# A change to a kernel

A Trainium2 kernel in Tile. Each change is traced through the code before it is run; then its result is given, and at the end why.

## The inputs

From the reference program:

~~~python
D_MODEL = 1024
BATCH = 1
SEQ = 512
DEPTH = 1
CHUNK = 64
Q_BLOCK = 128
N_HEADS_A = 4
HEAD_DIM_A = 128
D_QK_A = 2 * N_HEADS_A * HEAD_DIM_A
D_V_A = 2 * N_HEADS_A * HEAD_DIM_A
D_CONV = D_MODEL
CONV_WIDTH = 3
N_BUCKETS = 32
MAX_DISTANCE = 128
N_GROUPS = 4
EXPERTS_PER_GROUP = 8
N_EXPERTS = N_GROUPS * EXPERTS_PER_GROUP
TOP_K = 2
D_EXPERT = 512
MOE_BLOCK = 512
LN_EPS = 1e-5
RMS_EPS = 1e-6
DEEPNORM_ALPHA = (2.0 * DEPTH) ** 0.25
DEEPNORM_BETA = (8.0 * DEPTH) ** -0.25
N_IN = 2 * D_QK_A + D_V_A + 3 * D_CONV + 2 * D_MODEL
SPLITS = (D_QK_A, 2 * D_QK_A, 2 * D_QK_A + D_V_A,
          2 * D_QK_A + D_V_A + D_CONV, 2 * D_QK_A + D_V_A + 2 * D_CONV,
          2 * D_QK_A + D_V_A + 3 * D_CONV, 2 * D_QK_A + D_V_A + 3 * D_CONV + D_MODEL)
kernel_name = 'hybrid_diffattn_shortconv_hiermoe_deepnorm'
~~~

The reference program's inputs, by name, type and shape:

~~~text
x: float32 [1, 512, 1024]
ln_in_g: float32 [1024]
ln_in_b: float32 [1024]
w_in: float32 [1, 1024, 8192]
b_gate: float32 [1, 2, 1024]
lambda_q: float32 [1, 2, 128]
lambda_k: float32 [1, 2, 128]
subln_g: float32 [1, 256]
rel_bias: float32 [32, 4]
conv_w: float32 [1, 3, 1, 1024]
w_a_proj: float32 [1, 1024, 1024]
w_b_proj: float32 [1, 1024, 1024]
w_o: float32 [1, 1024, 1024]
ln1_g: float32 [1, 1024]
ln1_b: float32 [1, 1024]
w_group: float32 [1, 1024, 4]
b_group: float32 [1, 4]
w_sub: float32 [1, 4, 1024, 8]
b_sub: float32 [1, 4, 8]
w_gate_e: float32 [1, 32, 1024, 512]
w_up_e: float32 [1, 32, 1024, 512]
w_down_e: float32 [1, 32, 512, 1024]
ln2_g: float32 [1, 1024]
ln2_b: float32 [1, 1024]
~~~

## The kernel

This version passes the check below. Parts that the changes do not touch are left out, as marked.

~~~python
from contextlib import ExitStack
import numpy as np
import concourse.bass as bass
import concourse.tile as tile
from concourse import mybir
from concourse._compat import with_exitstack
from concourse.masks import make_identity
F32 = mybir.dt.float32
F32R = mybir.dt.float32r
BF = mybir.dt.bfloat16
I32 = mybir.dt.int32
AF = mybir.ActivationFunctionType
OP = mybir.AluOpType
AX = mybir.AxisListType
PE, ACT, DVE = mybir.EngineType.PE, mybir.EngineType.Activation, mybir.EngineType.DVE
PSUM = bass.MemoryType.PSUM
DRAM = bass.MemoryType.DRAM
S, D = 512, 1024
NT = S // 128
KC = D // 128
H = 4
NE, DE = 32, 512
ALPHA = 2.0 ** 0.25
LAM_INIT = 0.8 - 0.6
SCALE = 128.0 ** -0.5
NEG = -1e30
NPAGE = 22
NDIFF = 640
EARLY = 2
NP = NE // 2
AHEAD = 14
@with_exitstack
def block(ctx: ExitStack, tc, a, out, dump=None, stop=None):
    nc = tc.nc
    ctx.enter_context(tc.manual_schedule())
    pages = ctx.enter_context(tc.tile_pool(name="pages", bufs=NPAGE))
    small = ctx.enter_context(tc.tile_pool(name="small", bufs=1))
    dram = ctx.enter_context(tc.tile_pool(name="dram", bufs=1, space=DRAM))
    mix = ExitStack()
    work = mix.enter_context(tc.tile_pool(name="work", bufs=2))
    def page(name, shape=(128, 2048), dt=F32):
        return pages.tile(list(shape), dt, name=name, tag="pg")
    class Late:
        def __init__(self, name, dt):
            self.name, self.dt, self.pages = name, dt, {}
        def at(self, k):
            i = k // 4
            if i not in self.pages:
                self.pages[i] = page(f"{self.name}{i}", (128, 4, S), self.dt)
            return self.pages[i][:, k % 4, :]
    def rows_of(w):
        return w.rearrange("(k p) c -> p k c", p=128)
    def rsqrt_steps(dst, src, eps, scale, name):
        v = work.tile([128, 1], F32, name=name + "_v")
        i = work.tile([128, 1], I32, name=name + "_i")
        t = work.tile([128, 1], F32, name=name + "_t")
        y = i.bitcast(F32)
        nc.vector.tensor_scalar(v, src, scale, eps, op0=OP.mult, op1=OP.add)
# ... lines 59 to 71 left out
        yield
    def together(*gens, until=None):
        gens = list(gens)
        while gens and (until is None or until in gens):
            gens = [g for g in gens if next(g, "end") != "end"]
        return gens
    HALF = (slice(0, 512), slice(512, 1024))
    def norm_stats(t):
        st = work.tile([128, 4, 6], F32, name="ln_st")
        for i in range(2):
            nc.vector.bn_stats(st[:, i], t[:, HALF[i]])
        return st[:, 0:2]
    def norm_steps(st):
        mv = work.tile([128, 2], F32, name="ln_mv")
        rs = work.tile([128, 1], F32, name="ln_rs")
        nc.vector.bn_aggr(mv, st)
        yield mv, rs
        yield from rsqrt_steps(rs, mv[:, 1:2], 1e-5, 1.0, "ln")
    def normalize(t, mv, rs, g, b):
        for h in HALF:
            nc.vector.scalar_tensor_tensor(t[:, h], t[:, h], mv[:, 0:1], g[:, h], op0=OP.subtract, op1=OP.mult)
            nc.vector.scalar_tensor_tensor(t[:, h], t[:, h], rs, b[:, h], op0=OP.mult, op1=OP.add)
    def layer_norm(t, g, b, st, lead, *others):
        steps = norm_steps(st)
        mv, rs = next(steps)
        for _ in range(lead):
            next(steps)
        rest = together(steps, *others, until=steps)
        normalize(t, mv, rs, g, b)
        together(*rest)
    U = [page(f"u{i}", (128, 2, D)) for i in range(2)]
# ... lines 103 to 105 left out
    early = mix.enter_context(tc.tile_pool(name="early", bufs=1))
    relb = early.tile([32, H], F32, name="relb")
# ... lines 108 to 118 left out
    ident = small.tile([128, 128], F32, name="ident")
    make_identity(nc, ident)
    ones = small.tile([128, 128], F32, name="ones")
    nc.gpsimd.memset(ones, 1.0)
    class Unit:
        def __init__(self, src, name):
            self.src, self.name = src, name
        def load(self):
            self.raw = page("raw_" + self.name, (128, KC, 256))
            nc.sync.dma_start(self.raw, self.src)
        def split(self, eng=nc.vector, first=nc.vector):
            self.hi = page("hi_" + self.name, (128, KC, 256), F32R)
            self.lo = page("lo_" + self.name, (128, KC, 256), F32R)
            for k, eng in ((slice(0, 4), first), (slice(4, 8), eng)):
                nc.scalar.copy(self.hi[:, k], self.raw[:, k])
                eng.tensor_sub(self.lo[:, k], self.raw[:, k], self.hi[:, k].bitcast(F32))
    def win_unit(col):
        return Unit(w_in[:, :, col:col + 256], f"in{col}")
    units = [win_unit(2048 + 256 * j) for j in range(4)]
# ... lines 138 to 141 left out
    wa, wb, wo = rows_of(a["w_a_proj"][0]), rows_of(a["w_b_proj"][0]), rows_of(a["w_o"][0])
# ... lines 143 to 152 left out
    NU = len(units)
    state = {"load": 0, "split": 0}
    def prep(load_to, split_to, *engs):
        while state["load"] < min(load_to, NU):
            units[state["load"]].load()
            state["load"] += 1
        while state["split"] < min(split_to, NU):
            units[state["split"]].split(*engs)
            state["split"] += 1
    class Experts:
        def __init__(self):
            self.free, self.next, self.tiles = 0, 0, {}
            two = "(h g s) (p k) f -> s h p g k f"
            self.g, self.u = (a[n][0].rearrange(two, h=2, g=2, k=KC) for n in ("w_gate_e", "w_up_e"))
            self.d = a["w_down_e"][0].rearrange("(h g s) (j p) c -> s h p j g c", h=2, g=2, p=128)
            self.order = [(i, kind, n) for i in range(NP)
                          for kind, n in [(c, n) for n in range(4) for c in "gu"] + [("d", n) for n in range(4)]]
        def load(self, more=0):
            self.free += more
            while self.free and self.next < len(self.order):
                i, kind, n = self.order[self.next]
                src = getattr(self, kind)[i // 2, i % 2]
                if kind == "d":
                    t = page(f"w{kind}{i}_{n}", (128, 2, D))
                    nc.sync.dma_start(t, src[:, n])
                else:
                    t = page(f"w{kind}{i}_{n}", (128, 2, 2, DE))
                    nc.sync.dma_start(t, src[:, :, 2 * n:2 * n + 2])
                self.tiles[i, kind, n] = t
                self.next += 1
                self.free -= 1
        view = staticmethod(lambda ap: ap.rearrange("p (s g) -> p g s", g=4))
    experts = Experts()
    att = mix.enter_context(tc.tile_pool(name="att", bufs=2))
    ps_mm = mix.enter_context(tc.tile_pool(name="ps_mm", bufs=3, space=PSUM))
    ps_lg = mix.enter_context(tc.tile_pool(name="ps_lg", bufs=2, space=PSUM))
    ps_tp = mix.enter_context(tc.tile_pool(name="ps_tp", bufs=2, space=PSUM))
    ps_pv = mix.enter_context(tc.tile_pool(name="ps_pv", bufs=1, space=PSUM))
# ... lines 191 to 194 left out
    UTH = [page(f"uth{i}", (128, 4, S), F32R) for i in range(2)]
    UTL = [page(f"utl{i}", (128, 4, S), F32R) for i in range(2)]
    uth = lambda k: UTH[k // 4][:, k % 4, :]
    utl = lambda k: UTL[k // 4][:, k % 4, :]
    def transpose_split(src, dst_h, dst_l, tt):
        for i in range(2):
            ps = ps_tp.tile([128, 512], F32, name="tp")
            for k in range(4):
                nc.tensor.transpose(ps[:, k * 128:(k + 1) * 128],
                                    src[:, (i * 4 + k) * 128:(i * 4 + k + 1) * 128], ident)
            psv = ps.rearrange("p (k t) -> p k t", k=4)
            o = dst_h[i][:, :, tt * 128:(tt + 1) * 128]
            nc.scalar.copy(o, psv)
            nc.vector.tensor_sub(dst_l[i][:, :, tt * 128:(tt + 1) * 128], psv, o.bitcast(F32))
    V = [page(f"v{i}", (128, 2, D)) for i in range(2)]
    def tok_group(unit, lh, ll, tt, dst):
        ps = ps_mm.tile([128, 512], F32, name="mm")
        o = ps[:, 0:256]
        sl = slice(tt * 128, (tt + 1) * 128)
        for k in range(KC):
            nc.tensor.matmul(o, lh(k)[:, sl], unit.hi[:, k], start=(k == 0), stop=False)
            nc.tensor.matmul(o, ll(k)[:, sl], unit.hi[:, k], start=False, stop=False)
            nc.tensor.matmul(o, lh(k)[:, sl], unit.lo[:, k], start=False, stop=(k == KC - 1))
        dst(o)
    def v_group(j, tt):
        tok_group(units[j], uth, utl, tt,
                  lambda o: nc.vector.tensor_copy(V[tt // 2][:, tt % 2, j * 256:(j + 1) * 256], o))
    def normalize_apart(t, mv, rs, g, b):
        nb = work.tile([128, 1], F32, name="ln_nb")
        nc.vector.scalar_tensor_tensor(nb, mv[:, 0:1], -1.0, rs, op0=OP.mult, op1=OP.mult)
        for h in HALF:
            nc.scalar.activation(t[:, h], t[:, h], AF.Identity, scale=rs, bias=nb)
            nc.gpsimd.tensor_mul(t[:, h], t[:, h], g[:, h])
        yield
        for h in HALF:
            nc.vector.tensor_add(t[:, h], t[:, h], b[:, h])
    moments = {}
    def input_steps(tt):
        steps = norm_steps(norm_stats(u(tt)))
        moments[tt] = next(steps)
        yield
        yield from steps
    def apart(tt):
        return normalize_apart(u(tt), *moments[tt], g_in, b_in)
    biases = [page(f"bias{i}", (128, 2, 1024)) for i in range(2)]
    def bias_tile(h):
        for c in (slice(0, 512), slice(512, 640)):
            ps = ps_lg.tile([128, 512], F32, name="lg")
            o = ps[:, 0:c.stop - c.start]
            nc.tensor.matmul(o, relb_b[:, h], onehot[:, c])
            nc.scalar.copy(biases[h // 2][:, h % 2, c], o)
    def skew_bias(h):
        scr = dram.tile([128, NDIFF + 1], F32, name=f"scr{h}")
        nc.sync.dma_start(scr[:, 0:NDIFF], biases[h // 2][:, h % 2, 0:NDIFF])
        skew = scr.rearrange("p c -> (p c)")[127:127 + 128 * NDIFF].rearrange("(p c) -> p c", c=NDIFF)
        nc.sync.dma_start(BT[:, h], skew[:, 0:512])
        nc.gpsimd.memset(BT[0:64, h, 448:512], NEG)
# ... lines 252 to 291 left out
    wr = early.tile([128, KC, 36], F32, name="wr")
    rbias = early.tile([128, 36], F32, name="rbias")
    rrow = early.tile([1, 36], F32, name="rrow")
# ... lines 295 to 302 left out
    lam2 = early.tile([1, 4], F32, name="lam2")
# ... lines 304 to 309 left out
    pcol = early.tile([128, 42], F32, name="pcol")
    ps = ps_tp.tile([128, 512], F32, name="tp")
# ... lines 312 to 314 left out
    nlam = early.tile([128, 1], F32, name="nlam")
    ps = ps_tp.tile([128, 512], F32, name="tp")
    nc.tensor.matmul(ps[:, 0:1], ones[0:1, :], lam2[:, 3:4])
    nc.vector.tensor_copy(nlam, ps[:, 0:1])
    ps = ps_tp.tile([128, 512], F32, name="tp")
    nc.tensor.matmul(ps[:, 0:36], ones[0:1, :], rrow)
    nc.vector.tensor_copy(rbias, ps[:, 0:36])
    PV = ps_pv.tile([128, 2, 256], F32, name="pv")
    qk = {}
    NEXT = object()
    OTH, OTL = Late("oth", F32R), Late("otl", F32R)
    oth, otl = OTH.at, OTL.at
    def attention(h, qb):
        t = qk[h]
        W = (qb + 1) * 128
        P = att.tile([128, 2, 512], F32, name="p", bufs=3)
        lg = [ps_lg.tile([128, 512], F32, name="lg") for _ in range(2)]
        sm = work.tile([128, 8], F32, name="sm", bufs=6)
# ... lines 333 to 350 left out
        ps = ps_tp.tile([128, 512], F32, name="tp")
        for kt in range(qb + 1):
            nc.tensor.transpose(ps[:, kt * 128:(kt + 1) * 128], P[:, 0, kt * 128:(kt + 1) * 128], ident)
        pt = att.tile([128, 512], F32, name="pt")
# ... lines 355 to 361 left out
        o = att.tile([128, 2, 256], F32, name="o")
# ... lines 363 to 367 left out
        ps = ps_tp.tile([128, 512], F32, name="tp")
        sl = slice(qb * 128, (qb + 1) * 128)
# ... lines 370 to 382 left out
        def __init__(self):
            self.todo, self.run = [], []
        def step(self):
            if self.todo:
                self.run.append(attention(*self.todo.pop(0)))
            going, self.run = self.run, []
            while going:
                for g in list(going):
                    s = next(g, "end")
                    if s is not None:
                        going.remove(g)
                        if s is NEXT:
                            self.run.append(g)
    behind = Behind()
    def col_group(unit, c, xh, xl, dst):
        ps = ps_mm.tile([128, 512], F32, name="mm")
        sl = slice(c * 128, (c + 1) * 128)
        for k in range(KC):
            nc.tensor.matmul(ps, unit.hi[:, k, sl], xh(k), start=(k == 0), stop=False)
            nc.tensor.matmul(ps, unit.hi[:, k, sl], xl(k), start=False, stop=False)
            nc.tensor.matmul(ps, unit.lo[:, k, sl], xh(k), start=False, stop=(k == KC - 1))
        dst(ps)
    prep(6, 3)
    BT = page("bias_t", (128, H, 512))
    for tt in range(NT):
# ... lines 408 to 412 left out
    for tt in range(NT):
# ... lines 414 to 419 left out
        for kind in range(2):
# ... lines 421 to 433 left out
    M = Late("m", F32)
# ... lines 435 to 456 left out
    iota1 = small.tile([128, 128], F32, name="iota1")
    nc.gpsimd.iota(iota1, pattern=[[1, 128]], base=1, channel_multiplier=0,
                   allow_small_or_imprecise_dtypes=True)
    desc = small.tile([128, NE], F32, name="desc")
    nc.gpsimd.iota(desc, pattern=[[-1, NE]], base=NE, channel_multiplier=0,
                   allow_small_or_imprecise_dtypes=True)
    tri = early.tile([128, 128], BF, name="tri")
    onesb = early.tile([128, 128], BF, name="onesb")
# ... lines 465 to 467 left out
    row1 = small.tile([128, 1], F32, name="row1")
    nc.gpsimd.iota(row1, pattern=[[0, 1]], base=1, channel_multiplier=1,
                   allow_small_or_imprecise_dtypes=True)
    pairs = small.tile([NP, NP], BF, name="pairs")
    nc.gpsimd.tensor_copy(pairs, ident[0:NP, 0:NP])
    expert_no = small.tile([128, NE], F32, name="expert_no")
    nc.gpsimd.iota(expert_no, pattern=[[1, 8], [8, 4]], base=0, channel_multiplier=0,
                   allow_small_or_imprecise_dtypes=True)
    XH, XL = [], []
    part = lambda t, tt: t[tt // 2][:, tt % 2, :]
    RK = small.tile([128, NT, NE], F32, name="rk")
    G = small.tile([128, NT, NE], F32, name="g")
    GP = small.tile([128, NT, NP], F32, name="gp")
    POS = small.tile([128, NT, NP], F32, name="pos")
    POST = small.tile([NP, S], BF, name="post")
    MEM = early.tile([128, NT, NE], BF, name="mem")
    CNT = small.tile([128, NE], F32, name="cnt")
    CAP = small.tile([128, NE], F32, name="cap")
    SEL = small.tile([1, NP], I32, name="sel")
    czh, czl = Late("czh", F32R).at, Late("czl", F32R).at
    for j in range(4):
        T = page(f"conv{j}", (128, 4, S))
        def after_cc(c, o):
            nc.scalar.copy(T[:, c], o)
        def after_ch(c, o):
            k = 2 * j + c
            z, y = T[:, c], T[:, 2 + c]
            tap = lambda i: pcol[:, 16 + 8 * i + k:17 + 8 * i + k]
            nc.vector.tensor_mul(z, o, z)
            nc.scalar.activation(y, z, AF.Identity, scale=tap(2))
            nc.vector.scalar_tensor_tensor(y[:, 1:], z[:, :S - 1], tap(1), y[:, 1:],
                                           op0=OP.mult, op1=OP.add)
            nc.vector.scalar_tensor_tensor(y[:, 2:], z[:, :S - 2], tap(0), y[:, 2:],
                                           op0=OP.mult, op1=OP.add)
        def after_cb(c, o):
            k = 2 * j + c
            y = T[:, 2 + c]
            nc.vector.tensor_mul(y, o, y)
            nc.scalar.copy(czh(k), y)
            nc.vector.tensor_sub(czl(k), y, czh(k).bitcast(F32))
# ... lines 508 to 514 left out
    SB = Late("sb", F32)
# ... lines 516 to 531 left out
            def after_yb(o):
                nc.vector.tensor_mul(sb(k), o, sb(k))
                (nc.vector if k == KC - 1 else nc.gpsimd).tensor_add(m(k), m(k), sb(k))
                nc.scalar.copy(mth(k), m(k))
                nc.vector.tensor_sub(mtl(k), m(k), mth(k).bitcast(F32))
# ... lines 537 to 544 left out
    def o_group(j, tt):
        dst = u(tt)[:, j * 256:(j + 1) * 256]
        if j == 0:
            stats[tt] = work.tile([128, 4, 6], F32, name="ln_st")
        def to(o):
            nc.vector.scalar_tensor_tensor(dst, dst, ALPHA, o, op0=OP.mult, op1=OP.add)
            nc.vector.bn_stats(stats[tt][:, j], dst)
        tok_group(units[ui + j], mth, mtl, tt, to)
    rows, gates = {}, {}
    def turn_x(tt):
# ... lines 555 to 558 left out
        xt = att.tile([128, KC, 128], F32, name="xt", tag="p", bufs=3)
        for i in range(2):
            ps = ps_tp.tile([128, 512], F32, name="tp")
# ... lines 562 to 566 left out
    def parts_x(tt):
        x2 = u(tt)
        xk = x2.rearrange("t (p k) -> t k p", k=KC)
        h, l = (part(t, tt).rearrange("t (k p) -> t k p", k=KC) for t in (XH, XL))
        nc.scalar.copy(h, xk)
        nc.gpsimd.tensor_sub(l, xk, h.bitcast(F32))
        nc.gpsimd.tensor_scalar(x2, x2, ALPHA, None, op0=OP.mult)
    def logits(tt):
        xt = rows[tt]
        ps = ps_pv.tile([128, 256], F32, name="pv")
        for k in range(KC):
            nc.tensor.matmul(ps[:, 0:36], xt[:, k, :], wr[:, k, :], start=(k == 0), stop=(k == KC - 1))
        rows[tt] = ps[:, 0:36]
    grouped = lambda ap: ap.rearrange("p (g s) -> p g s", g=4)
    def gate_steps(tt):
        L = work.tile([128, 36], F32, name="L", bufs=1)
        nc.vector.tensor_add(L, rows.pop(tt), rbias)
        yield
        w = work.tile([128, 16], F32, name="rw")
        col = lambda i: w[:, i:i + 1]
        t4 = work.tile([128, 4], F32, name="t4", bufs=1)
        no = work.tile([128, 4], F32, name="no", bufs=1)
        ms = work.tile([128, NE], F32, name="ms", bufs=1)
        ky = work.tile([128, NE], F32, name="ky", bufs=1)
        oh = [work.tile([128, NE], F32, name=f"oh{i}") for i in range(2)]
# ... lines 592 to 598 left out
        nc.vector.reduce_max(col(3), no, axis=AX.X)
# ... lines 600 to 618 left out
    def rank(tt):
        mem = MEM[:, tt, :]
        rk = ps_tp.tile([128, 512], F32, name="tp")
        for i in range(tt):
            nc.tensor.matmul(rk[:, 0:NE], onesb, MEM[:, i, :], start=(i == 0), stop=False)
        nc.tensor.matmul(rk[:, 0:NE], tri, mem, start=(tt == 0), stop=True)
        nc.vector.scalar_tensor_tensor(experts.view(RK[:, tt, :]), grouped(rk[:, 0:NE]), 1.0, grouped(mem),
                                       op0=OP.add, op1=OP.mult)
    of_pair = lambda ap: ap.rearrange("p t (i j) -> p t i j", j=2)
    def positions():
        A, B = of_pair(RK)[:, :, :, 0], of_pair(RK)[:, :, :, 1]
        ta, tb, tc_, td = (work.tile([128, NT, NP], F32, name=f"pos{i}", bufs=1) for i in range(4))
# ... lines 631 to 642 left out
    def counts():
        ct = ps_tp.tile([128, 512], F32, name="tp")
        for i in range(NT):
            nc.tensor.matmul(ct[:, 0:NE], onesb, MEM[:, i, :], start=(i == 0), stop=(i == NT - 1))
        nc.vector.tensor_copy(experts.view(CNT), grouped(ct[:, 0:NE]))
        nc.gpsimd.memset(CAP[:, 0::2], 64.0)
        nc.vector.tensor_scalar(CAP[:, 1::2], CNT[:, 0::2], 32.5, 32.0, op0=OP.is_lt, op1=OP.mult)
        nc.vector.tensor_scalar(CAP[:, 1::2], CAP[:, 1::2], 64.0, None, op0=OP.add)
        nc.vector.tensor_scalar(SEL, CNT[0:1, 0::2], 32.5, None, op0=OP.is_lt)
    def ratio(tt):
        w, _ = gates[tt]
        nc.scalar.activation(w[:, 9:10], w[:, 8:9], AF.Exp)
    def weight_steps(tt):
        w, oh = gates.pop(tt)
        col = lambda i: w[:, i:i + 1]
        g = experts.view(G[:, tt, :])
        nc.vector.scalar_tensor_tensor(col(10), col(9), 1.0, col(2), op0=OP.add, op1=OP.mult)
# ... lines 660 to 666 left out
        yield
    def slots(dst, j, tt):
        nc.vector.tensor_tensor(dst, iota1.unsqueeze(1).to_broadcast([128, 2, 128]),
                                POS[:, tt, 2 * j:2 * j + 2].unsqueeze(2).to_broadcast([128, 2, 128]),
                                op=OP.is_equal)
# ... lines 672 to 674 left out
    for tt in range(NT):
# ... lines 676 to 717 left out
    work = ctx.enter_context(tc.tile_pool(name="late", bufs=2))
    mw = ctx.enter_context(tc.tile_pool(name="mw", bufs=2))
    ps_y = ctx.enter_context(tc.tile_pool(name="ps_y", bufs=1, space=PSUM))
    ps_x = ctx.enter_context(tc.tile_pool(name="ps_x", bufs=4, space=PSUM))
    ps_gu = ctx.enter_context(tc.tile_pool(name="ps_gu", bufs=1, space=PSUM))
    GU = [ps_gu.tile([128, DE], F32, name=f"gu{i}") for i in range(2)]
    Y = [ps_y.tile([128, 512], F32, name=f"y{i}") for i in range(2)]
    bank = lambda: ps_x.tile([128, 512], F32, name="x")
    disp, weight = {}, {}
    def dispatch(j):
        S_ = mw.tile([128, NT, 2, 128], F32R, name="S", bufs=1)
        for tt in range(NT):
            slots(S_[:, tt], j, tt)
        XG = page(f"xg{j}", (128, KC, 256))
        disp[j] = XG
        yield
        for k in range(KC):
            if k % 2 == 0:
                ps = bank()
            o = ps[:, (k % 2) * 256:(k % 2) * 256 + 256]
            sl = slice(k * 128, (k + 1) * 128)
            for tt in range(NT):
                nc.tensor.matmul(o, part(XH, tt)[:, sl], S_[:, tt], start=(tt == 0), stop=False)
                nc.tensor.matmul(o, part(XL, tt)[:, sl], S_[:, tt], start=False, stop=(tt == NT - 1))
            if k % 2:
                nc.scalar.copy(XG[:, k - 1:k + 1], ps.rearrange("p (k s) -> p k s", k=2))
                yield
        ps = bank()
        for i in range(2):
            for tt in range(NT):
                nc.tensor.matmul(ps[:, 2 * i:2 * i + 2], S_[:, tt, i].bitcast(F32), GP[:, tt, 2 * j:2 * j + 2],
                                 start=(tt == 0), stop=(tt == NT - 1))
        w = mw.tile([128, 4], F32, name="w")
        nc.scalar.copy(w, ps[:, 0:4])
        for i in range(2):
            weight[2 * j + i] = w[:, 3 * i:3 * i + 1]
        yield
    def select(i):
        return nc.values_load(SEL[0:1, i:i + 1], engines=(PE,), min_val=0, max_val=1,
                              skip_runtime_bounds_check_because="a comparison's result")
    def of_rows(t, sel, p):
        t = t[:, bass.ds(sel, 1)] if p == 0 else t[:, p // 2:p // 2 + 1]
        return t.rearrange("p o c -> p (o c)")
    def up(i, sel):
        base = i % 2 * 128
        for k in range(KC):
            for t, kind in zip(GU, "gu"):
                w = experts.tiles[i, kind, k // 2][:, :, k % 2]
                for p in range(4):
                    nc.tensor.matmul(t[32 * p:32 * p + 32], disp[i // 2][:, k, base + 32 * p:base + 32 * p + 32],
                                     of_rows(w, sel, p), start=(k == 0), stop=(k == KC - 1))
            if k % 2:
                experts.load(2)
            yield
    def act(gate, up_, w):
        h = mw.tile([128, DE], F32, name="h", bufs=1)
        nc.scalar.activation(h, gate, AF.Silu)
        nc.vector.scalar_tensor_tensor(h, h, w, up_, op0=OP.mult, op1=OP.mult)
        return h
    def turn(h):
        ps = bank()
        for f in range(4):
            nc.tensor.transpose(ps[:, f * 128:(f + 1) * 128], h[:, f * 128:(f + 1) * 128], ident)
        ht = mw.tile([128, 4, 128], F32, name="ht")
        nc.scalar.copy(ht, ps.rearrange("p (f s) -> p f s", f=4))
        return ht
    def down(i, sel, ht):
        for f in range(4):
            for hf in range(2):
                w = experts.tiles[i, "d", f][:, :, HALF[hf]]
                for p in range(4):
                    nc.tensor.matmul(Y[hf][32 * p:32 * p + 32], ht[:, f, 32 * p:32 * p + 32],
                                     of_rows(w, sel, p), start=(f == 0), stop=(f == 3))
        experts.load(4)
    def parts_y(ys):
        YS = mw.tile([128, 2, D], F32R, name="ys", bufs=1)
        for c, y in zip(HALF, ys):
            nc.scalar.copy(YS[:, 0, c], y)
        for c, y in zip(HALF, ys):
            nc.vector.tensor_sub(YS[:, 1, c], y, YS[:, 0, c].bitcast(F32))
        return YS
    def rows_of(i):
        ps = bank()
        nc.tensor.matmul(ps, pairs[:, i:i + 1].to_broadcast([NP, 128]), POST)
        st = mw.tile([128, S], F32R, name="st", bufs=1)
        nc.vector.tensor_scalar(st, ps, row1, None, op0=OP.is_equal)
        return st
    def combine(st, YS):
        for tt in range(NT):
            for c in HALF:
                ps = bank()
                for n in range(2):
                    nc.tensor.matmul(ps, st[:, tt * 128:(tt + 1) * 128], YS[:, n, c], start=(n == 0), stop=(n == 1))
                o = u(tt)[:, c]
                nc.vector.tensor_add(o, o, ps)
                yield
    def advance(gen, n=99):
        for _ in range(n):
            if gen is None or next(gen, "end") == "end":
                return
    NCH = small.tile([128, NE], F32, name="nch")
    START = small.tile([128, NE], F32, name="start")
    NPASS = small.tile([1, 1], I32, name="npass")
    OVER = small.tile([128, NT, NE], F32, name="over")
    PASS = small.tile([128, 1], F32, name="pass")
    def count_over():
        t, o = (mw.tile([128, NE], F32, name=f"over{i}", bufs=1) for i in range(2))
        nc.gpsimd.tensor_sub(o, CNT, CAP)
        nc.gpsimd.tensor_scalar(NCH, o, 0.5, None, op0=OP.is_gt)
        for n in (128.5, 256.5, 384.5):
            nc.gpsimd.tensor_scalar(t, o, n, None, op0=OP.is_gt)
            nc.gpsimd.tensor_add(NCH, NCH, t)
        nc.gpsimd.tensor_copy(o, NCH)
        for n in (1, 2, 4, 8, 16):
            nc.gpsimd.tensor_copy(t, o)
            nc.gpsimd.tensor_add(o[:, n:], t[:, n:], t[:, :NE - n])
        nc.gpsimd.tensor_sub(START, o, NCH)
        nc.gpsimd.tensor_copy(NPASS, o[0:1, NE - 1:NE])
        nc.gpsimd.tensor_sub(OVER, RK, CAP.unsqueeze(1).to_broadcast([128, NT, NE]))
        nc.gpsimd.memset(PASS, 0.0)
    def one_pass():
        sm = mw.tile([128, 6, NE], F32, name="sm", bufs=1)
        t4 = mw.tile([128, 3, NT], F32, name="t4", bufs=1)
        no = mw.tile([1, 1], I32, name="no", bufs=1)
        big = mw.tile([128, NT, NE], F32, name="big", bufs=1)
        chunk, ind, tmp = sm[:, 0], sm[:, 1], sm[:, 2]
        col = lambda i: sm[:, 3, i:i + 1]
        nc.vector.tensor_scalar(chunk, START, PASS, -1.0, op0=OP.subtract, op1=OP.mult)
        nc.vector.tensor_tensor(tmp, chunk, NCH, op=OP.is_lt)
        nc.vector.scalar_tensor_tensor(ind, chunk, -0.5, tmp, op0=OP.is_gt, op1=OP.mult)
        nc.vector.tensor_scalar(PASS, PASS, 1.0, None, op0=OP.add)
        nc.vector.tensor_mul(tmp, ind, expert_no)
        nc.vector.reduce_sum(col(0), tmp, axis=AX.X)
        nc.vector.tensor_copy(no, col(0)[0:1])
        ev = nc.values_load(no[0:1, 0:1], min_val=0, max_val=NE - 1)
        pages_ = {}
        for n in range(2):
            for c, w in (("g", "w_gate_e"), ("u", "w_up_e")):
                t = page(f"over{c}{n}", (128, 4, DE))
                nc.sync.dma_start(t, a[w][0].rearrange("e (p k) f -> e p k f", k=KC)[bass.ds(ev, 1), :, 4 * n:4 * n + 4])
                pages_[c, n] = t
        for n in range(2):
            t = page(f"overd{n}", (128, 2, D))
            nc.sync.dma_start(t, a["w_down_e"][0].rearrange("e (j p) c -> e p j c", p=128)[bass.ds(ev, 1), :, 2 * n:2 * n + 2])
            pages_["d", n] = t
        nc.vector.tensor_mul(tmp, ind, chunk)
        nc.vector.reduce_sum(col(1), tmp, axis=AX.X)
        nc.vector.tensor_scalar(col(1), col(1), 128.0, None, op0=OP.mult)
        each = ind.unsqueeze(1).to_broadcast([128, NT, NE])
        nc.vector.tensor_tensor(big, OVER, each, op=OP.mult)
        nc.vector.reduce_sum(t4[:, 0], big, axis=AX.X)
        nc.vector.tensor_scalar(t4[:, 0], t4[:, 0], col(1), None, op0=OP.subtract)
        nc.vector.tensor_tensor(big, experts_g, each, op=OP.mult)
        nc.vector.reduce_sum(t4[:, 1], big, axis=AX.X)
        so = mw.tile([128, NT, 128], F32R, name="so", tag="S", bufs=1)
        for tt in range(NT):
            nc.vector.tensor_scalar(so[:, tt], iota1, t4[:, 0, tt:tt + 1], None, op0=OP.is_equal)
        xt = page("over_x", (128, KC, 128))
        for n in range(2):
            ps = bank()
            for k in range(4):
                o = ps[:, k * 128:(k + 1) * 128]
                sl = slice((4 * n + k) * 128, (4 * n + k + 1) * 128)
                for tt in range(NT):
                    nc.tensor.matmul(o, part(XH, tt)[:, sl], so[:, tt], start=(tt == 0), stop=False)
                    nc.tensor.matmul(o, part(XL, tt)[:, sl], so[:, tt], start=False, stop=(tt == NT - 1))
            nc.scalar.copy(xt[:, 4 * n:4 * n + 4], ps.rearrange("p (k s) -> p k s", k=4))
        ps = bank()
        for tt in range(NT):
            nc.tensor.matmul(ps[:, 0:2], so[:, tt].bitcast(F32), t4[:, 1, tt:tt + 1].to_broadcast([128, 2]),
                             start=(tt == 0), stop=(tt == NT - 1))
        w = mw.tile([128, 4], F32, name="w")
        nc.scalar.copy(w[:, 0:2], ps[:, 0:2])
        ps = bank()
        for tt in range(NT):
            nc.tensor.transpose(ps[:, tt * 128:(tt + 1) * 128], so[:, tt].bitcast(F32), ident)
        st = mw.tile([128, S], F32R, name="st2", bufs=1)
        nc.scalar.copy(st, ps)
        gu = [bank() for _ in range(2)]
        for k in range(KC):
            for t, c in zip(gu, "gu"):
                nc.tensor.matmul(t, xt[:, k], pages_[c, k // 4][:, k % 4], start=(k == 0), stop=(k == KC - 1))
        ht = turn(act(*gu, w[:, 0:1]))
        ys = [bank() for _ in range(2)]
        for f in range(4):
            for t, c in zip(ys, HALF):
                nc.tensor.matmul(t, ht[:, f], pages_["d", f // 2][:, f % 2, c], start=(f == 0), stop=(f == 3))
        advance(combine(st, parts_y(ys)))
    experts_g = G
    POS_T = bank()
    for tt in range(NT):
        nc.tensor.transpose(POS_T[0:NP, tt * 128:(tt + 1) * 128], POS[:, tt], ident)
    nc.scalar.copy(POST, POS_T[0:NP])
    coming = dispatch(0)
    advance(coming, 2)
    sels = {0: select(0)}
    steps = up(0, sels[0])
    for _ in range(3):
# ... lines 916 to 919 left out
    for i in range(NP):
# ... lines 921 to 925 left out
        advance(steps)
        h = act(*GU, weight[i])
        if i == 0:
            count_over()
        else:
            st = rows_of(i - 1)
            adding = combine(st, YS)
        if i == NP - 1:
            gb_2 = page("gb_2", (128, 2, D))
            nc.sync.dma_start(gb_2[:, 0], a["ln2_g"].to_broadcast([128, D]))
            nc.sync.dma_start(gb_2[:, 1], a["ln2_b"].to_broadcast([128, D]))
        for _ in range(2):
            advance(coming, 1)
            advance(adding, 3)
        ht = turn(h)
        advance(adding, 2)
        if i % 2:
            advance(coming)
        if i == NP - 1:
            npass = nc.values_load(NPASS[0:1, 0:1], min_val=0, max_val=16)
            with tc.If(npass > 0):
                with tc.For_i(0, npass):
                    one_pass()
        down(i, sels[i], ht)
        YS = parts_y(Y)
        if i + 1 < NP:
            steps = up(i + 1, sels[i + 1])
    last_rows = rows_of(NP - 1)
    last_banks = [*GU, *(bank() for _ in range(4)), *Y]
    banks = {}
    mv = work.tile([128, NT, 2], F32, name="mv2", bufs=1)
    rs = work.tile([128, NT], F32, name="rs2", bufs=1)
    nb = work.tile([128, NT], F32, name="nb2", bufs=1)
    def sums(tt):
        banks[tt] = last_banks[2 * tt:2 * tt + 2]
        for h, ps in zip(HALF, banks[tt]):
            nc.tensor.matmul(ps, ident, u(tt)[:, h], start=True, stop=False)
        st = work.tile([128, 2, 6], F32, name="st2", bufs=3)
        yield
        for hf, ps in enumerate(banks[tt]):
            for i in range(2):
                nc.tensor.matmul(ps, last_rows[:, tt * 128:(tt + 1) * 128], YS[:, i, HALF[hf]],
                                 start=False, stop=(i == 1))
            nc.vector.bn_stats(st[:, hf], ps)
            yield
        nc.vector.bn_aggr(mv[:, tt], st)
        yield
    def halves_on_vector(tt):
        return HALF if tt == NT - 1 else HALF[1:]
    def centre(tt):
        for h in halves_on_vector(tt):
            nc.vector.scalar_tensor_tensor(u(tt)[:, h], banks[tt][h.start // 512], mv[:, tt, 0:1], gb_2[:, 0, h],
                                           op0=OP.subtract, op1=OP.mult)
            yield
    def send(tt, h, eng=nc.sync):
        eng.dma_start(out[0, tt * 128:(tt + 1) * 128, h], u(tt)[:, h])
    def scale(tt):
# ... lines 983 to 1000 left out
    def deviation(tt):
        c = slice(tt, tt + 1)
        yield from rsqrt_steps(rs[:, c], mv[:, tt, 1:2], 1e-5, 1.0, "ln2")
        nc.vector.scalar_tensor_tensor(nb[:, c], mv[:, tt, 0:1], -1.0, rs[:, c], op0=OP.mult, op1=OP.mult)
        yield
    def both(*gens):
        for _ in range(4):
            for g in gens:
                next(g)
        return gens
# ... lines 1011 to 1019 left out
def t5_onehot():
    rel = np.arange(NDIFF, dtype=np.int32) - (S - 1)
    n = np.abs(rel)
    nf = np.maximum(n, 1).astype(np.float32)
    large = 8 + (np.log(nf / np.float32(8)) / np.float32(np.log(16.0)) * np.float32(8)).astype(np.int32)
    large = np.minimum(large, 15)
    b = np.where(rel > 0, 16, 0) + np.where(n < 8, n, large)
    return (b[None, :] == np.arange(32)[:, None]).astype(np.float32)
def kernel(**inputs):
# ... lines 1029 to 1033 left out
    a = {n: nc.dram_tensor("in_" + n, v.shape, mybir.dt.from_np(v.dtype), kind="ExternalInput").ap()
         for n, v in arrays.items()}
    out = nc.dram_tensor("out", (1, S, D), F32, kind="ExternalOutput").ap()
# ... lines 1037 to 1041 left out
~~~

## The check

Each version is built for the chip and then run in the instruction-level simulator with its race detector on. The run must end, and the outputs must be finite and agree with the reference within bounds. A version can fail by a data race, a semaphore race, a deadlock, NaN or inf, wrong values, a read of memory that it has not written, or a refusal by the build. The simulator fills memory that was never written with NaN and refuses most reads of bytes that still belong to an earlier tile. Tile gives a tile its slot at its first write; tiles of one tag take their slots in the order in which the code first writes them, while other ready work may be reordered; a deadlock over slots is found when the kernel is built. The race detector takes semaphore waits and drains, with what follows from them, as order. Queue order serves between TensorE's matmuls and transposes, except in the row-tile case below; on another engine it does not order a compute instruction's write after an earlier compute instruction's read, whatever the distance. It also counts as data races, when nothing orders them, two engines on one PSUM bank and 32-partition quadrant, reads included; two matmuls from different row tiles of one tiling mode into one bank and quadrant; and two Pool instructions in which different Q7 cores both read or both write the same 16 partitions, the cores being counted from each operand's start partition. A wait on an engine's compute instruction covers its earlier compute instructions. Most reads of SBUF or PSUM bytes last written under another tensor's name are refused, padding included.

## Change 1, to the kernel above

~~~diff
--- before.py
+++ after.py
@@ -159,6 +159,16 @@
         while state["split"] < min(split_to, NU):
             units[state["split"]].split(*engs)
             state["split"] += 1
+    def one_expert(ev, kind, n, t=None):
+        if kind == "d":
+            t = page(f"over{kind}{n}", (128, 2, D)) if t is None else t
+            src = a["w_down_e"][0].rearrange("e (j p) c -> e p j c", p=128)[bass.ds(ev, 1), :, 2 * n:2 * n + 2]
+        else:
+            t = page(f"over{kind}{n}", (128, 4, DE)) if t is None else t
+            src = a[{"g": "w_gate_e", "u": "w_up_e"}[kind]][0].rearrange("e (p k) f -> e p k f", k=KC)
+            src = src[bass.ds(ev, 1), :, 4 * n:4 * n + 4]
+        nc.sync.dma_start(t, src)
+        return t
     class Experts:
         def __init__(self):
             self.free, self.next, self.tiles = 0, 0, {}
@@ -167,17 +177,20 @@
             self.d = a["w_down_e"][0].rearrange("(h g s) (j p) c -> s h p j g c", h=2, g=2, p=128)
             self.order = [(i, kind, n) for i in range(NP)
                           for kind, n in [(c, n) for n in range(4) for c in "gu"] + [("d", n) for n in range(4)]]
+            self.order[-4:] = [("over", c, n) for n in range(2) for c in "gu"] + self.order[-4:] + \
+                [("over", "d", n) for n in range(2)]
         def load(self, more=0):
             self.free += more
             while self.free and self.next < len(self.order):
                 i, kind, n = self.order[self.next]
-                src = getattr(self, kind)[i // 2, i % 2]
-                if kind == "d":
+                if i == "over":
+                    t = one_expert(self.over, kind, n)
+                elif kind == "d":
                     t = page(f"w{kind}{i}_{n}", (128, 2, D))
-                    nc.sync.dma_start(t, src[:, n])
+                    nc.sync.dma_start(t, self.d[i // 2, i % 2][:, n])
                 else:
                     t = page(f"w{kind}{i}_{n}", (128, 2, 2, DE))
-                    nc.sync.dma_start(t, src[:, :, 2 * n:2 * n + 2])
+                    nc.sync.dma_start(t, getattr(self, kind)[i // 2, i % 2][:, :, 2 * n:2 * n + 2])
                 self.tiles[i, kind, n] = t
                 self.next += 1
                 self.free -= 1
@@ -725,22 +738,33 @@
     bank = lambda: ps_x.tile([128, 512], F32, name="x")
     disp, weight = {}, {}
     def dispatch(j):
-        S_ = mw.tile([128, NT, 2, 128], F32R, name="S", bufs=1)
+        SO = mw.tile([128, NT, 384], F32R, name="S", bufs=1)
+        S_ = SO[:, :, 0:256].rearrange("p t (i s) -> p t i s", i=2)
         for tt in range(NT):
             slots(S_[:, tt], j, tt)
         XG = page(f"xg{j}", (128, KC, 256))
         disp[j] = XG
+        more = j == NP // 2 - 1
+        if more:
+            one_hot(SO[:, :, 256:384])
+            over["x"] = mw.tile([128, KC, 64], F32, name="xo", bufs=1)
         yield
         for k in range(KC):
-            if k % 2 == 0:
+            if k % 2 == 0 or more:
                 ps = bank()
-            o = ps[:, (k % 2) * 256:(k % 2) * 256 + 256]
+            c = 0 if more else k % 2 * 256
+            o = ps[:, c:c + (320 if more else 256)]
             sl = slice(k * 128, (k + 1) * 128)
             for tt in range(NT):
-                nc.tensor.matmul(o, part(XH, tt)[:, sl], S_[:, tt], start=(tt == 0), stop=False)
-                nc.tensor.matmul(o, part(XL, tt)[:, sl], S_[:, tt], start=False, stop=(tt == NT - 1))
+                r = SO[:, tt, 0:320 if more else 256]
+                nc.tensor.matmul(o, part(XH, tt)[:, sl], r, start=(tt == 0), stop=False)
+                nc.tensor.matmul(o, part(XL, tt)[:, sl], r, start=False, stop=(tt == NT - 1))
+            if more:
+                nc.scalar.copy(XG[:, k], ps[:, 0:256])
+                nc.scalar.copy(over["x"][:, k], ps[:, 256:320])
+            elif k % 2:
+                nc.scalar.copy(XG[:, k - 1:k + 1], ps.rearrange("p (k s) -> p k s", k=2))
             if k % 2:
-                nc.scalar.copy(XG[:, k - 1:k + 1], ps.rearrange("p (k s) -> p k s", k=2))
                 yield
         ps = bank()
         for i in range(2):
@@ -751,6 +775,8 @@
         nc.scalar.copy(w, ps[:, 0:4])
         for i in range(2):
             weight[2 * j + i] = w[:, 3 * i:3 * i + 1]
+        if more:
+            rows_over(SO[:, :, 256:384])
         yield
     def select(i):
         return nc.values_load(SEL[0:1, i:i + 1], engines=(PE,), min_val=0, max_val=1,
@@ -771,15 +797,17 @@
             yield
     def act(gate, up_, w):
         h = mw.tile([128, DE], F32, name="h", bufs=1)
+        h = h[:, 0:gate.shape[1]]
         nc.scalar.activation(h, gate, AF.Silu)
         nc.vector.scalar_tensor_tensor(h, h, w, up_, op0=OP.mult, op1=OP.mult)
         return h
     def turn(h):
         ps = bank()
-        for f in range(4):
+        n = h.shape[1]
+        for f in range(n // 128):
             nc.tensor.transpose(ps[:, f * 128:(f + 1) * 128], h[:, f * 128:(f + 1) * 128], ident)
         ht = mw.tile([128, 4, 128], F32, name="ht")
-        nc.scalar.copy(ht, ps.rearrange("p (f s) -> p f s", f=4))
+        nc.scalar.copy(ht[:, 0:n // 128], ps[:, 0:n].rearrange("p (f s) -> p f s", s=128))
         return ht
     def down(i, sel, ht):
         for f in range(4):
@@ -815,17 +843,22 @@
         for _ in range(n):
             if gen is None or next(gen, "end") == "end":
                 return
+    over = {}
     NCH = small.tile([128, NE], F32, name="nch")
     START = small.tile([128, NE], F32, name="start")
     NPASS = small.tile([1, 1], I32, name="npass")
+    NO = small.tile([1, 1], I32, name="no")
     OVER = small.tile([128, NT, NE], F32, name="over")
     PASS = small.tile([128, 1], F32, name="pass")
+    PLACE = small.tile([128, 2, NT], F32, name="place")
+    HALF_ROWS = small.tile([128, 2], F32, name="half_rows")
+    experts_g = G
     def count_over():
         t, o = (mw.tile([128, NE], F32, name=f"over{i}", bufs=1) for i in range(2))
         nc.gpsimd.tensor_sub(o, CNT, CAP)
         nc.gpsimd.tensor_scalar(NCH, o, 0.5, None, op0=OP.is_gt)
-        for n in (128.5, 256.5, 384.5):
-            nc.gpsimd.tensor_scalar(t, o, n, None, op0=OP.is_gt)
+        for n in range(1, 7):
+            nc.gpsimd.tensor_scalar(t, o, 64.0 * n + 0.5, None, op0=OP.is_gt)
             nc.gpsimd.tensor_add(NCH, NCH, t)
         nc.gpsimd.tensor_copy(o, NCH)
         for n in (1, 2, 4, 8, 16):
@@ -835,10 +868,10 @@
         nc.gpsimd.tensor_copy(NPASS, o[0:1, NE - 1:NE])
         nc.gpsimd.tensor_sub(OVER, RK, CAP.unsqueeze(1).to_broadcast([128, NT, NE]))
         nc.gpsimd.memset(PASS, 0.0)
-    def one_pass():
-        sm = mw.tile([128, 6, NE], F32, name="sm", bufs=1)
-        t4 = mw.tile([128, 3, NT], F32, name="t4", bufs=1)
-        no = mw.tile([1, 1], I32, name="no", bufs=1)
+        nc.gpsimd.tensor_scalar(HALF_ROWS[:, 1:2], row1, 64.5, None, op0=OP.is_gt)
+        nc.gpsimd.tensor_scalar(HALF_ROWS[:, 0:1], row1, 64.5, None, op0=OP.is_lt)
+    def next_pass():
+        sm = mw.tile([128, 4, NE], F32, name="sm", bufs=1)
         big = mw.tile([128, NT, NE], F32, name="big", bufs=1)
         chunk, ind, tmp = sm[:, 0], sm[:, 1], sm[:, 2]
         col = lambda i: sm[:, 3, i:i + 1]
@@ -848,62 +881,83 @@
         nc.vector.tensor_scalar(PASS, PASS, 1.0, None, op0=OP.add)
         nc.vector.tensor_mul(tmp, ind, expert_no)
         nc.vector.reduce_sum(col(0), tmp, axis=AX.X)
-        nc.vector.tensor_copy(no, col(0)[0:1])
-        ev = nc.values_load(no[0:1, 0:1], min_val=0, max_val=NE - 1)
-        pages_ = {}
-        for n in range(2):
-            for c, w in (("g", "w_gate_e"), ("u", "w_up_e")):
-                t = page(f"over{c}{n}", (128, 4, DE))
-                nc.sync.dma_start(t, a[w][0].rearrange("e (p k) f -> e p k f", k=KC)[bass.ds(ev, 1), :, 4 * n:4 * n + 4])
-                pages_[c, n] = t
-        for n in range(2):
-            t = page(f"overd{n}", (128, 2, D))
-            nc.sync.dma_start(t, a["w_down_e"][0].rearrange("e (j p) c -> e p j c", p=128)[bass.ds(ev, 1), :, 2 * n:2 * n + 2])
-            pages_["d", n] = t
+        nc.vector.tensor_copy(NO, col(0)[0:1])
         nc.vector.tensor_mul(tmp, ind, chunk)
         nc.vector.reduce_sum(col(1), tmp, axis=AX.X)
-        nc.vector.tensor_scalar(col(1), col(1), 128.0, None, op0=OP.mult)
+        nc.vector.tensor_scalar(col(1), col(1), 64.0, None, op0=OP.mult)
         each = ind.unsqueeze(1).to_broadcast([128, NT, NE])
         nc.vector.tensor_tensor(big, OVER, each, op=OP.mult)
-        nc.vector.reduce_sum(t4[:, 0], big, axis=AX.X)
-        nc.vector.tensor_scalar(t4[:, 0], t4[:, 0], col(1), None, op0=OP.subtract)
+        nc.vector.reduce_sum(PLACE[:, 0], big, axis=AX.X)
+        nc.vector.tensor_scalar(PLACE[:, 0], PLACE[:, 0], col(1), None, op0=OP.subtract)
         nc.vector.tensor_tensor(big, experts_g, each, op=OP.mult)
-        nc.vector.reduce_sum(t4[:, 1], big, axis=AX.X)
-        so = mw.tile([128, NT, 128], F32R, name="so", tag="S", bufs=1)
+        nc.vector.reduce_sum(PLACE[:, 1], big, axis=AX.X)
+    def expert_of_pass(**kw):
+        return nc.values_load(NO[0:1, 0:1], min_val=0, max_val=NE - 1, **kw)
+    def one_hot(dst):
         for tt in range(NT):
-            nc.vector.tensor_scalar(so[:, tt], iota1, t4[:, 0, tt:tt + 1], None, op0=OP.is_equal)
-        xt = page("over_x", (128, KC, 128))
-        for n in range(2):
-            ps = bank()
-            for k in range(4):
-                o = ps[:, k * 128:(k + 1) * 128]
-                sl = slice((4 * n + k) * 128, (4 * n + k + 1) * 128)
-                for tt in range(NT):
-                    nc.tensor.matmul(o, part(XH, tt)[:, sl], so[:, tt], start=(tt == 0), stop=False)
-                    nc.tensor.matmul(o, part(XL, tt)[:, sl], so[:, tt], start=False, stop=(tt == NT - 1))
-            nc.scalar.copy(xt[:, 4 * n:4 * n + 4], ps.rearrange("p (k s) -> p k s", k=4))
+            nc.vector.tensor_scalar(dst[:, tt].rearrange("p (c s) -> p c s", c=2),
+                                    iota1[:, 0:64].unsqueeze(1).to_broadcast([128, 2, 64]),
+                                    PLACE[:, 0, tt:tt + 1], None, op0=OP.is_equal)
+    def rows_over(so):
+        twice = [so[:, tt].bitcast(F32) for tt in range(NT)]
         ps = bank()
         for tt in range(NT):
-            nc.tensor.matmul(ps[:, 0:2], so[:, tt].bitcast(F32), t4[:, 1, tt:tt + 1].to_broadcast([128, 2]),
+            nc.tensor.matmul(ps[:, 0:2], twice[tt], PLACE[:, 1, tt:tt + 1].to_broadcast([128, 2]),
                              start=(tt == 0), stop=(tt == NT - 1))
-        w = mw.tile([128, 4], F32, name="w")
-        nc.scalar.copy(w[:, 0:2], ps[:, 0:2])
+        over["w"] = mw.tile([128, 2], F32, name="wo", bufs=1)
+        nc.scalar.copy(over["w"], ps[:, 0:2])
         ps = bank()
         for tt in range(NT):
-            nc.tensor.transpose(ps[:, tt * 128:(tt + 1) * 128], so[:, tt].bitcast(F32), ident)
-        st = mw.tile([128, S], F32R, name="st2", bufs=1)
-        nc.scalar.copy(st, ps)
-        gu = [bank() for _ in range(2)]
+            nc.tensor.matmul(ps[:, tt * 128:(tt + 1) * 128], twice[tt], ident)
+        over["st"] = page("over_st", (128, 4, S), F32R)
+        for c in range(2):
+            nc.vector.tensor_scalar(over["st"][:, c], ps, HALF_ROWS[:, c:c + 1], None, op0=OP.mult)
+    def up_over(x, w):
+        gu = [bank()[:, 0:256] for _ in range(2)]
         for k in range(KC):
-            for t, c in zip(gu, "gu"):
-                nc.tensor.matmul(t, xt[:, k], pages_[c, k // 4][:, k % 4], start=(k == 0), stop=(k == KC - 1))
-        ht = turn(act(*gu, w[:, 0:1]))
-        ys = [bank() for _ in range(2)]
+            for t, kind in zip(gu, "gu"):
+                for p in range(4):
+                    nc.tensor.matmul(t[32 * p:32 * p + 32], x[:, k, p % 2 * 32:p % 2 * 32 + 32],
+                                     w[kind, k // 4][:, k % 4, p // 2 * 256:p // 2 * 256 + 256],
+                                     start=(k == 0), stop=(k == KC - 1))
+        return gu
+    def down_over(ht, w):
+        y = bank()
         for f in range(4):
-            for t, c in zip(ys, HALF):
-                nc.tensor.matmul(t, ht[:, f], pages_["d", f // 2][:, f % 2, c], start=(f == 0), stop=(f == 3))
-        advance(combine(st, parts_y(ys)))
-    experts_g = G
+            for p in range(4):
+                nc.tensor.matmul(y[32 * p:32 * p + 32], ht[:, f % 2, f // 2 * 64 + p % 2 * 32:f // 2 * 64 + p % 2 * 32 + 32],
+                                 w["d", f // 2][:, f % 2, HALF[p // 2]], start=(f == 0), stop=(f == 3))
+        return y
+    def parts_over(YO, y):
+        nc.scalar.copy(YO[:, 0], y)
+        nc.vector.tensor_sub(YO[:, 1], y, YO[:, 0].bitcast(F32))
+    def other_pass(w):
+        next_pass()
+        ev = expert_of_pass()
+        for c, n in w:
+            one_expert(ev, c, n, w[c, n])
+        SO = mw.tile([128, NT, 384], F32R, name="S", bufs=1)
+        one_hot(SO[:, :, 0:128])
+        rows_over(SO[:, :, 0:128])
+        x = mw.tile([128, KC, 64], F32, name="xo", bufs=1)
+        ps = bank()
+        for k in range(KC):
+            o = ps[:, k * 64:(k + 1) * 64]
+            sl = slice(k * 128, (k + 1) * 128)
+            for tt in range(NT):
+                nc.tensor.matmul(o, part(XH, tt)[:, sl], SO[:, tt, 0:64], start=(tt == 0), stop=False)
+                nc.tensor.matmul(o, part(XL, tt)[:, sl], SO[:, tt, 0:64], start=False, stop=(tt == NT - 1))
+        nc.scalar.copy(x, ps.rearrange("p (k s) -> p k s", k=KC))
+        ht = turn(act(*up_over(x, w), over["w"][:, 0:1]))
+        YO = over["st"][:, 2:4]
+        parts_over(YO, down_over(ht, w))
+        for tt in range(NT):
+            for i, c in enumerate(HALF):
+                ps = bank()
+                for n in range(2):
+                    nc.tensor.matmul(ps, over["st"][:, i, tt * 128:(tt + 1) * 128], YO[:, n],
+                                     start=(n == 0), stop=(n == 1))
+                nc.vector.tensor_add(u(tt)[:, c], u(tt)[:, c], ps)
     POS_T = bank()
     for tt in range(NT):
         nc.tensor.transpose(POS_T[0:NP, tt * 128:(tt + 1) * 128], POS[:, tt], ident)
@@ -927,7 +981,11 @@
         h = act(*GU, weight[i])
         if i == 0:
             count_over()
-        else:
+        if i == 2:
+            next_pass()
+            experts.over = expert_of_pass(engines=(mybir.EngineType.SP,),
+                                          skip_runtime_bounds_check_because="the number of an expert")
+        if i:
             st = rows_of(i - 1)
             adding = combine(st, YS)
         if i == NP - 1:
@@ -937,19 +995,37 @@
         for _ in range(2):
             advance(coming, 1)
             advance(adding, 3)
-        ht = turn(h)
+        if i < NP - 1:
+            ht = turn(h)
         advance(adding, 2)
         if i % 2:
             advance(coming)
-        if i == NP - 1:
+        if i < NP - 1:
+            down(i, sels[i], ht)
+        if i == NP - 2:
             npass = nc.values_load(NPASS[0:1, 0:1], min_val=0, max_val=16)
-            with tc.If(npass > 0):
-                with tc.For_i(0, npass):
-                    one_pass()
-        down(i, sels[i], ht)
-        YS = parts_y(Y)
-        if i + 1 < NP:
+            tc.mark_branch_hint_location("other passes", hint=(npass > 1), engines=[PE])
+        if i < NP - 1:
+            YS = parts_y(Y)
             steps = up(i + 1, sels[i + 1])
+    last_rows = rows_of(NP - 1)
+    YO = over["st"][:, 2:4]
+    nc.gpsimd.memset(YO.bitcast(F32), 0.0)
+    over_w = {(c, n): experts.tiles["over", c, n] for n in range(2) for c in "gud"}
+    over_st = over["st"]
+    with tc.If(npass > 0) as some:
+        gu = up_over(over["x"], over_w)
+        ht = turn(h)
+        h2 = act(*gu, over["w"][:, 0:1])
+        down(NP - 1, sels[NP - 1], ht)
+        y = down_over(turn(h2), over_w)
+        parts_over(YO, y)
+        with tc.If(npass > 1, label="other passes"):
+            with tc.For_i(1, npass):
+                other_pass(over_w)
+    with some.Else():
+        down(NP - 1, sels[NP - 1], turn(h))
+    YS = parts_y(Y)
     last_rows = rows_of(NP - 1)
     last_banks = [*GU, *(bank() for _ in range(4)), *Y]
     banks = {}
@@ -964,6 +1040,7 @@
         yield
         for hf, ps in enumerate(banks[tt]):
             for i in range(2):
+                nc.tensor.matmul(ps, over_st[:, hf, tt * 128:(tt + 1) * 128], YO[:, i], start=False, stop=False)
                 nc.tensor.matmul(ps, last_rows[:, tt * 128:(tt + 1) * 128], YS[:, i, HALF[hf]],
                                  start=False, stop=(i == 1))
             nc.vector.bn_stats(st[:, hf], ps)
~~~

### Trace

1. The hunks, in order.
- `one_expert`: loads one expert into tag `pg` pages, or into a given tile.
- `Experts.order`: six "over" entries are added, 192 to 198.
- `dispatch`: tag `S` grows to [128,4,384]; j=7 adds 64 columns, tile `xo` and `rows_over`.
- `act` and `turn`: variable width.
- New small tiles `NO`, `PLACE`, `HALF_ROWS`.
- `count_over`: chunks of 64.
- `one_pass` splits into `next_pass`, `expert_of_pass`, `one_hot`, `rows_over`, `up_over`, `down_over`, `parts_over`, `other_pass`.
- Main loop: `next_pass` at i=2, `npass` at i=14, and the last `turn`/`down` move into an If/Else; `memset` of `YO`.
- `sums`: two more matmuls per bank.

2. Is `self.over` set before it is read? It is set at i=2. The "over" entries sit at positions 188-191 and 196-197. With `AHEAD = 14` and 12 loads per pair, loading stands near position 40 at i=2. The calls to `experts.load` in the left-out lines are not seen. By the printed lines, the credits of `up(15)` (8) bring the cursor to 14+15·12+8 = 202 ≥ 198, so `experts.tiles["over", c, n]` is filled by then.

3. Is `over["x"]` ready? `more` holds at j=7, which serves pairs 14 and 15. `PLACE` is written at i=2, earlier than `one_hot`. The output `ps[:, 0:320]` is 1280 bytes, inside one bank, and each k takes a fresh `bank()`. Both copies out are on ScalarE. `SO[:, :, 256:384]` is wholly written, 2×64 columns per tt. For j<7 only columns 0:256 are written and read.

4. SBUF growth per partition: `S` +2048, `xo` +2048, `sm` 768 to 512 (−256), `st2` −2048, `t4` and `no` removed, `wo`, `NO`, `PLACE`, `HALF_ROWS` added at about 32 bytes each. The net is about +1.9 KiB. In `late` and `mw`, the rest is `ys` 8192, `h` 2048, `ht` 4096, `st` 2048, `S` 6144, `xo` 2048 and small tiles, about 26 KiB in all. The pages take 180,224 bytes and `small` about 7 KiB. The sum is near 209-211 KB against about 212,992; with lines left out, the byte total is not formed here. The space question stays open.

5. Page slots, 22 of 8 KiB. Fixed tiles late in the loop are U (2), XH (2), XL (2), one or two `xg`, `over_st` from i=13 and `gb_2` at i=15. At the If, these live pages are needed: U 2, XH/XL 4 (read in `other_pass`), `gb_2`, `over_st`, six over pages and four d pages of pair 15. That makes 18. During `up(15)` there are 8 g/u pages plus `xg7`. Positions 188 to 193 wait on pages that `up(14)` and `down(14)` free in order, and 194 to 197 on pages that `up(15)` frees. The over pages queue behind the g/u pages of pair 15, so the SP queue is not blocked ahead of them. The count fits.

6. Tag `S` inside the loop: `other_pass` takes the slot, whose last reader is `rows_over` at j=7, outside and earlier. That slot is free.

7. Tag `h`, bufs=1. The old `h` is written at i=15 outside the If. Inside: `ht = turn(h)`, then `h2 = act(*gu, …)` allocates a new tile of tag `h`. The old `h` is also read in the Else arm, `turn(h)`, traced later. A tile's release depends on all its accessors, and that includes the Else-arm transposes. `h2` needs the only slot inside the If arm, while the old tile still has a reader in the Else arm, which follows the If block in trace order. An If block is scheduled as one unit, so `h2` cannot wait past it. Could the release be made per arm? No printed line releases `h` early. On the stated rule, `h2` waits for a slot that is released only after a later block.

8. Tag `xo`, bufs=1. `over["x"]` comes from outside, and its last read is `up_over` in the If arm. `other_pass` then allocates a new `xo` in the nested loop. The outer tile has no reader after that point. The question here is that of step 7: the outer tile is read inside the arm, and the nested loop there asks for its slot.

9. Tag `wo`, bufs=1, follows the same pattern. The last outer read is in `act` for `h2`, before the loop allocates its own.

10. `rows_over` in the loop takes a new page `over_st` while the outer `over_st` lives on for `sums`. That makes 19 pages at most. The outer `over_st` and `YO` names were bound before the If, so `sums` reads the outer tile. Its planes 0:2 are written at j=7, and planes 2:4 by `memset` and, when npass>0, by `parts_over`.

11. The `memset` goes through `YO.bitcast(F32)` into a float32r tile that matmuls read as float32r. Zero is exact in either form. Elsewhere the bitcast view appears only on reads. Whether the build objects to such a producer, the Trainium skill does not say, so it remains a lesser risk.

12. `last_rows = rows_of(NP - 1)` appears twice on tag `st`, bufs=1. The first has no reader and is released after its write.

13. PSUM in the If arm: `gu` takes 2 of the 4 `x` banks, `turn(h)` a third, freed after its copy; then `turn(h2)`, then `y`. That is at most 3 live. In `up_over`, each p writes quadrant p with its own `start` at k=0, so the groups are independent. K=128 throughout, so these are column tiles only.

14. Values: partitions 0-63 of `gu` hold slots with features 0:256, and partitions 64-127 hold features 256:512. `turn` gives `ht[:, j, half*64+slot]` = feature half·256+128j+q. `down_over` with f uses j=f%2, half=f//2, so row block f = 2·half+j, which matches `w["d", f//2][:, f%2]`. `y` partitions 64-127 hold `HALF[1]`, and `HALF_ROWS[:,1]` selects rows 65-128. With no overflow, `ind`=0, `PLACE`=0 and the one-hot is zero. The capacity is at least 64, so overflow ≤448 = 7 chunks, covered by the thresholds 0.5 to 384.5. The `npass` bound of 16 holds: at most 1024 assignments. The arithmetic agrees.

15. Weighing. The values and banks close. The sharpest fault is the single slot of `h`: it is requested inside the If arm while the earlier tile is still read in the Else arm. This would be met at build time on every schedule. Space and the `memset` view are possible refusals ranked below it. The forecast is a deadlock over slots.

Verdict before the run: it deadlocks (chance of passing: 36 in 100).

### Result

The version deadlocked.

~~~text
DeadlockException: Deadlock detected!
Tile h_8265 (needed by I-8266, InstActivation from kernel.py::801) is waiting for a slot of tag 'h' (without tag= or offset=, a tile's tag is its name) of pool 'mw' (bufs=1); all of that tag's slots are held by h_8144.
If the tiles on a line above must be live at the same time, raise bufs= for their tag or give some of them another tag.
  line 1114, in kernel: with tile.TileContext(nc) as tc:
~~~

## Why change 1 failed

Another version passed the same check. Against the failing version:

~~~diff
--- before.py
+++ after.py
@@ -796,8 +796,8 @@
                 experts.load(2)
             yield
     def act(gate, up_, w):
-        h = mw.tile([128, DE], F32, name="h", bufs=1)
-        h = h[:, 0:gate.shape[1]]
+        n = gate.shape[1]
+        h = mw.tile([128, n], F32, name=f"h{n}", bufs=1)
         nc.scalar.activation(h, gate, AF.Silu)
         nc.vector.scalar_tensor_tensor(h, h, w, up_, op0=OP.mult, op1=OP.mult)
         return h
@@ -854,7 +854,8 @@
     HALF_ROWS = small.tile([128, 2], F32, name="half_rows")
     experts_g = G
     def count_over():
-        t, o = (mw.tile([128, NE], F32, name=f"over{i}", bufs=1) for i in range(2))
+        both = mw.tile([128, 2, NE], F32, name="over", tag="sm", bufs=1)
+        t, o = both[:, 0], both[:, 1]
         nc.gpsimd.tensor_sub(o, CNT, CAP)
         nc.gpsimd.tensor_scalar(NCH, o, 0.5, None, op0=OP.is_gt)
         for n in range(1, 7):
@@ -872,7 +873,7 @@
         nc.gpsimd.tensor_scalar(HALF_ROWS[:, 0:1], row1, 64.5, None, op0=OP.is_lt)
     def next_pass():
         sm = mw.tile([128, 4, NE], F32, name="sm", bufs=1)
-        big = mw.tile([128, NT, NE], F32, name="big", bufs=1)
+        big = mw.tile([128, NT, NE], F32, name="big", tag="h256", bufs=1)
         chunk, ind, tmp = sm[:, 0], sm[:, 1], sm[:, 2]
         col = lambda i: sm[:, 3, i:i + 1]
         nc.vector.tensor_scalar(chunk, START, PASS, -1.0, op0=OP.subtract, op1=OP.mult)
@@ -904,7 +905,7 @@
         for tt in range(NT):
             nc.tensor.matmul(ps[:, 0:2], twice[tt], PLACE[:, 1, tt:tt + 1].to_broadcast([128, 2]),
                              start=(tt == 0), stop=(tt == NT - 1))
-        over["w"] = mw.tile([128, 2], F32, name="wo", bufs=1)
+        over["w"] = mw.tile([128, 2], F32, name="wo")
         nc.scalar.copy(over["w"], ps[:, 0:2])
         ps = bank()
         for tt in range(NT):
@@ -939,7 +940,7 @@
         SO = mw.tile([128, NT, 384], F32R, name="S", bufs=1)
         one_hot(SO[:, :, 0:128])
         rows_over(SO[:, :, 0:128])
-        x = mw.tile([128, KC, 64], F32, name="xo", bufs=1)
+        x = page("over_x", (128, KC, 64))
         ps = bank()
         for k in range(KC):
             o = ps[:, k * 64:(k + 1) * 64]
~~~

The build found a slot deadlock on tag `h` of pool `mw`, `bufs=1`. The message does not name the call sites. h_8144 is likely the last pair's `h = act(*GU, weight[i])`, written before `tc.If(npass > 0)`. h_8265 is likely `h2 = act(*gu, over["w"][:, 0:1])` inside the arm, whose Silu is I-8266.

The rule comes from the message: two tiles of a one-slot tag cannot be live together. The change moved the last pair's `turn(h)` into both arms, so the old tile is still read in `some.Else()`, traced after `h2`, and keeps the slot. Whether the Else reader alone holds it, or any outer tile read inside the arm stays held, is not run.

In the passing kernel `act` had the same tag. There `ht = turn(h)` stood before the If, so `h` had no reader left when `one_pass` called `act`.

The repair, `name=f"h{n}"`, gives tags `h512` and `h256`, each with its own slot. That cures the conflict. It also gives `wo` two slots and moves the loop's `x` to a page, removing two similar reuses.

By the code only one arm runs and `turn(h)` precedes `h2`.

On a chip. The build stops while the instructions are being ordered, so no program exists and nothing reaches a chip.

The trace in hindsight. Step 7 decided it, by the matching cause.

Step 4 is false in these places. "about +1.9 KiB": 2048+2048−256−2048 = 1792 bytes plus a few tens, about 1.8 KiB. "`small` about 7 KiB": the printed tiles add to about 5.5 KiB. "near 209-211 KB against about 212,992": its own terms, 180,224 bytes plus 7 KiB plus 26 KiB, give 214,016 bytes (209 KiB), which is above the 212,992 bytes (208 KiB) it is set against.

Steps 2, 4 and 5 rested on left-out lines (the use of `AHEAD`, `experts.load` calls, allocations). Step 7's exclusion of a per-arm release was an inference, which the message supports.

The `memset` through `YO.bitcast(F32)` (step 11) remains in the passing version, so the check does not refuse it. Steps 8 and 9 stay open: the passing version changes both `xo` and `wo`, and the original forms past this deadlock are not run.

To carry over. When a change moves the last read of a `bufs=1` tile into the arms of an If/Else, check whether either arm allocates that tag again, including through a shared helper.
